# A change to a kernel

A Trainium2 kernel in raw Bass. Each change is traced through the code before it is run; then its result is given, and at the end why.

## The inputs

From the reference program:

~~~python
D_MODEL = 1024
BATCH = 1
SEQ = 256
DEPTH = 2
N_A = DEPTH // 2
N_B = DEPTH - N_A
HEAD_DIM = 64
MIX_WIDTH = D_MODEL
MEM_HEADS = 4
MEM_WIDTH = MEM_HEADS * HEAD_DIM
MEM_LEN = 256
CONV_CH = MIX_WIDTH - MEM_WIDTH
CONV_K = 3
NSA_HEADS = CONV_CH // HEAD_DIM
NSA_KV_GROUPS = 2
NSA_HPG = NSA_HEADS // NSA_KV_GROUPS
N_BRANCH = 3
NSA_Q_WIDTH = NSA_HEADS * HEAD_DIM
NSA_GATE_WIDTH = NSA_HEADS * N_BRANCH
CMP_LEN = 32
CMP_STRIDE = 16
CMP_HIDDEN = 256
SEL_BLOCK = 64
SEL_TOPK = 16
N_LOCAL_SEL = 2
WINDOW = 512
Q_BLOCK = 128
REL_BUCKETS = 32
REL_MAX_DIST = 1024
FF_DIM = 4 * D_MODEL
EPS = 1e-6
NEG = -1e30
FORCE_SCORE = 1e4
DEPTH_2 = 1
CHUNK = 64
NORM_EPS = 1e-6
RWKV_HEAD = 64
RWKV_WIDTH = D_MODEL
RWKV_HEADS = RWKV_WIDTH // RWKV_HEAD
DECAY_LORA = 64
AAA_LORA = 64
GATE_LORA = 128
RWKV_GN_EPS = 64e-5
RWKV_SPLITS = (RWKV_WIDTH, 2 * RWKV_WIDTH, 3 * RWKV_WIDTH, 3 * RWKV_WIDTH + DECAY_LORA, 3 * RWKV_WIDTH + DECAY_LORA + AAA_LORA)
SSD_WIDTH = 2 * D_MODEL
def setup_inputs(seed=0):
    out = dict(first_inputs(seed))
    for name, value in second_inputs(seed + 1).items():
        if name != "x":
            out[name + "_2"] = value
    return out
def setup_inputs(seed=0):
    import zlib
    import numpy as np
    out = dict(_drawn_inputs(seed))
    spreads = {}
    factors = {'b_q_gain': 5.214,
     'k_gain': 3.906,
     'mem_norm': 4.303,
     'mem_q_gain': 8.0,
     'mem_k_gain': 4.683,
     'b_gate_2': 3.558,
     'rwkv_w_decay_2': 4.713,
     'rwkv_k_k_2': 8.729,
     'rwkv_ln_g_2': 5.847,
     'rwkv_ln_b_2': 8.0,
     'ssd_norm_g_2': 3.428,
     'b_router_group_2': 38.469,
     'b_router_expert_2': 42.945,
     'cmp_pos': 2.811,
     'rwkv_r_k_2': 4.353,
     'ffn_norm_g_2': 4.361}
    for name, (base, spread) in spreads.items():
        noise = np.random.default_rng([zlib.crc32(name.encode()), seed]).standard_normal(out[name].shape)
        drawn = base * np.exp(spread * noise) if base else spread * noise
        out[name] = jnp.asarray(drawn.astype(out[name].dtype))
    for name, factor in factors.items():
        out[name] = (out[name] * factor).astype(out[name].dtype)
    return out
~~~

## The kernel

This version passes the check below. Parts that the changes do not touch are left out, as marked.

~~~python
from contextlib import ExitStack, contextmanager
import numpy as np
import concourse.bass as bass
from concourse import mybir
F32 = mybir.dt.float32
F32R = mybir.dt.float32r
BF16 = mybir.dt.bfloat16
I32 = mybir.dt.int32
ALU = mybir.AluOpType
ACT = mybir.ActivationFunctionType
AX = mybir.AxisListType
P = 128
S = 256
NT = S // P
D = 1024
KD = D // P
HD = 64
NEG = -1e30
EPS = 1e-6
CONV_CH = 768
NH = CONV_CH // HD
G = 2
HPG = NH // G
MW = 256
MH = MW // HD
M = 256
FF = 4096
NBK = 32
CMP_L, CMP_S = 32, 16
NC = S // CMP_S - 1
CMP_H = 256
RW = 1024
RH = RW // HD
RC = RW // P
LORA = 64
R_COLS = 3 * RW + 2 * LORA + P
SW = 2048
SH = SW // HD
SG = 4
SN = 128
XBC = SW + 2 * SG * SN
KAPPA = float(np.exp(-0.5))
GN_EPS = 64e-5
NE, NG, EPG, DE = 32, 4, 8, 512
RING = 4
SLOTS = 128
FAR = 1024.0
UC = 512
# ... lines 49 to 53 left out
def constants():
# ... lines 55 to 60 left out
    level = []
    for b in (1, 2, 4, 8, 16, 32, 64):
        blk = i // b
# ... lines 64 to 70 stand in the diff
    parts["headsel"] = np.arange(2)[None, :] == (i // HD)[:, None]
    parts["cmp_rows"] = (i[:, None] + P * np.arange(NT)[None, :]) >= CMP_L - 1
    parts["desc4"] = np.broadcast_to(4.0 - np.arange(4), (P, 4))
# ... lines 74 to 82 left out
    return np.concatenate([np.asarray(v, np.float32) for v in parts.values()], 1), at
class Chain:
    def __init__(self, eng, sem):
        self.eng, self.sem, self.n = eng, sem, 0
# ... lines 87 to 92 left out
    pe.matmul(dst, left[0], right[0], start=start, stop=False, skip_group_check=inside)
    pe.matmul(dst, left[0], right[1], start=False, stop=False, skip_group_check=inside)
    return pe.matmul(dst, left[1], right[0], start=False, stop=stop, skip_group_check=inside)
class Stream:
    def __init__(self, slots, sems):
        self.slots, self.sems = slots, sems
        self.src = []
        self.need = {}
        self.done = {}
        self.issued = 0
    def count(self):
        loads = [0] * RING
        for n, src in enumerate(self.src):
# ... lines 106 to 109 left out
        _, kc, cols = self.src[n]
# ... lines 111 to 114 left out
    def load(self, sp, n):
        src, kc, cols = self.src[n]
        before = [u for u in range(n - RING, -1, -RING) if self.src[u] is not None][:1]
        if before and before[0] in self.done:
            sp.wait_ge(*self.done[before[0]])
# ... lines 120 to 125 left out
def program(nc, a, out, at, dumps=()):
    with ExitStack() as ctx:
        seen = {}
        def sb(name, shape, dt=F32, on=None):
            seen[name] = seen.get(name, 0) + 1
            name = name if seen[name] == 1 else f"{name}_{seen[name]}"
            return (on or ctx).enter_context(nc.sbuf_tensor(name, shape, dt))
        used, cooling = [], []
        def sem(name):
            used.append(nc.alloc_semaphore(name=f"{name}_{len(seen)}_{len(used)}"))
            return used[-1]
# ... lines 137 to 149 left out
        ps = ctx.enter_context(nc.psum_tensor("ps", [P, 8, 512], F32))
# ... lines 151 to 155 left out
        def c_(name):
            lo, hi = at[name]
            return const[:, lo:hi]
        ident = c_("ident")
# ... lines 160 to 165 left out
                    def _(sp):
                        sp.dma_start(dd, t[tuple(slice(None) for _ in t.shape)]).then_inc(ds, 16)
                        sp.wait_ge(ds, 16)
        stream = Stream(slots, [ctx.enter_context(nc.semaphore(f"weights_landed_{s}")) for s in range(RING)])
# ... lines 170 to 178 left out
        def columns(w, c0, c1, rows=D):
# ... lines 180 to 218 left out
        def stage(name, n_jobs, produce, consume, on_vector=lambda j: j % 2 == 0, uses=(), loads=()):
# ... lines 220 to 236 left out
                def _(dve):
                    chain = Chain(dve, chain_v)
                    for j in range(n_jobs):
                        if on_vector(j):
                            dve.wait_ge(full, j + 1)
                            consume(dve, j, bank(j), chain, True).then_inc(free_v, 1)
                @block.scalar
                def _(act):
                    chain = Chain(act, chain_a)
                    for j in range(n_jobs):
                        if not on_vector(j):
                            act.wait_ge(full, j + 1)
                            consume(act, j, bank(j), chain, False).then_inc(free_a, 1)
# ... lines 250 to 257 left out
        def split_stage(name, units, consume, src, pair=None, depth=3, on_vector=lambda j: j % 2 == 0, loads=(),
                        act_then=None, dve_then=None):
# ... lines 260 to 382 left out
                        def empty(j):
                            if on_vector(j):
                                dve.wait_ge(full, j + 1)
                                consume(dve, j, bank(j), chain, True).then_inc(free_v, 1)
# ... lines 387 to 402 left out
        def token_products(u0, n_units, width=UC):
            return [(u0 + n, 0, [(n * NT + t, "token", 0, width, t, True, True) for t in range(NT)])
                    for n in range(n_units)]
        def copy(eng, vector, dst, src):
            return eng.tensor_copy(dst, src) if vector else eng.activation(dst, src, ACT.Copy)
        def feature_chunk(pe, u, c0, width, dst, src=None):
# ... lines 409 to 412 left out
        def token_tile(pe, u, c0, width, t, dst, src=None, first=True, last=True):
# ... lines 414 to 451 left out
        for name, _, n in gain_rows:
# ... lines 453 to 463 left out
        cmp2 = sb("cmp_w2", [P, 2, 2, HD], on=first)
        mem_kT = sb("mem_kT", [P, 2, MW // P, M], on=first)
        mem_v = sb("mem_v", [P, 2, M // P, MW], on=first)
# ... lines 467 to 471 left out
                def _(sp):
                    sp.wait_ge(x_landed, 16)
                    sp.wait_ge(bias_out, 16)
# ... lines 475 to 480 left out
                def _(pool):
                    pool.memset(rows[:, :, :], 0.0).then_inc(cleared, 1)
# ... lines 483 to 532 left out
        def norm(name, src, outs, scaled=None):
# ... lines 534 to 587 left out
        def head_norm(name, items, copies=()):
            sums, means, roots, scale = (sem(f"{name}_{s}") for s in ("squares", "means", "roots", "scale"))
            with meeting() as block:
                @block.scalar
                def _(act):
                    for dst, src, sq, st, g, k in items:
                        act.activation(sq, src, ACT.Square).then_inc(sums, 1)
# ... lines 595 to 598 left out
                def _(dve):
                    for n, (dst, src, sq, st, g, k) in enumerate(items):
                        dve.wait_ge(sums, n + 1)
                        dve.tensor_reduce(st[:, 0], sq, AX.X, ALU.add).then_inc(means, 1)
# ... lines 603 to 608 left out
                    for n, (dst, src, sq, st, g, k) in enumerate(items):
                        shape = list(src.shape)
                        dve.wait_ge(roots, n + 1)
                        dve.reciprocal(st[:, 0], st[:, 1]).then_inc(scale, 1)
                        dve.wait_ge(scale, at + 1)
                        dve.tensor_tensor(sq, src, st[:, 0].unsqueeze(3).broadcast_to(shape), ALU.mult)\
                            .then_inc(scale, 1)
                        dve.wait_ge(scale, at + 2)
# ... lines 617 to 619 left out
        def heads(v):
            return v.rearrange("p t (h d) -> p t h d", d=HD)
        def memory(memT):
            with ExitStack() as on:
                kv = sb("mem_kv", [P, 2, NT, 2 * MW], on=on)
# ... lines 625 to 627 left out
                def produce(pe, j, bank):
                    layer, t = divmod(j, NT)
# ... lines 630 to 640 left out
                def turn(pe, j, bank):
                    layer, pair = divmod(j, MW // P)
                    for t in range(NT):
                        mm = pe.transpose(bank[:, t * P:(t + 1) * P], kn[:, layer, t, pair * P:(pair + 1) * P], ident)
# ... lines 645 to 791 stand in the diff
                dst = x[:, t, half * UC:(half + 1) * UC]
                return eng.tensor_tensor(dst, dst, bank, ALU.add)
            split_stage(name, token_products(u0, 2), consume, src, on_vector=lambda j: True, depth=2)
        def turn_into(name, src, chunks, dst, dst0=0, scale=None):
# ... lines 796 to 806 left out
        def turn_into_pair(name, src, chunks, pair, scale=None):
            turned, led, left = sem(name + "_turned"), sem(name + "_hi"), sem(name + "_lo")
            with meeting() as block:
                @block.tensor
                def _(pe):
                    for c in range(chunks):
                        if c >= 8:
                            pe.wait_ge(left, c - 7)
                        for t in range(NT):
                            mm = pe.transpose(ps[:, c % 8, t * P:(t + 1) * P], src[:, t, c * P:(c + 1) * P], ident)
                        mm.then_inc(turned, 1)
                @block.scalar
                def _(act):
                    for c in range(chunks):
                        act.wait_ge(turned, c + 1)
                        act.activation(pair[0][:, c, :], ps[:, c % 8, 0:S], ACT.Copy, scale=scale(c) if scale else 1.0)\
                            .then_inc(led, 1)
                @block.vector
                def _(dve):
                    for c in range(chunks):
                        dve.wait_ge(led, c + 1)
                        dve.scalar_tensor_tensor(pair[1][:, c, :], ps[:, c % 8, 0:S], scale(c) if scale else 1.0,
                                                 pair[0][:, c, :].bitcast(F32), ALU.mult, ALU.subtract)\
                            .then_inc(left, 1)
# ... lines 831 to 834 left out
        def mlp(layer, h_pair):
# ... lines 836 to 844 left out
            ups, rect, squared, hid_hi, hid_lo, downs, closed, w_hi, w_lo = \
                (sem(f"mlp{layer}_{s}") for s in ("ups", "rectified", "squared", "hid_hi", "hid_lo", "downs",
# ... lines 847 to 965 left out
        def conv_layer():
            with ExitStack() as on:
# ... lines 968 to 970 left out
                cat = sb("cat", [P, KD, S], on=on)
# ... lines 972 to 981 left out
                with meeting() as block:
                    @block.vector
                    def _(dve):
# ... lines 985 to 1000 left out
                            n += nconv
                            dve.wait_ge(conv_step, n)
# ... lines 1003 to 1034 stand in the diff
                pair = sb("cmp_pairs", [P, 2, G, S], on=on2)
                flat = sb("cmp_flat", [P, 2, CMP_L // 2, G * NC], on=on2)
                u0 = unit["kv"]
# ... lines 1038 to 1079 left out
                stage("cmp1", 2, mlp1, lambda eng, j, bank, chain, vector:
                      eng.activation(hidden[:, j, :], bank[0:G * NC, 0:CMP_H], ACT.Gelu_apprx_tanh),
                      on_vector=lambda j: False, uses={u1: 0, u1 + 1: 1})
# ... lines 1083 to 1091 left out
                kc = sb("cmp_k", [NC, 1, G, HD], on=on2)
                dup = sb("kn_dup", [P, 2, NT, G, 2, HD], on=on2)
                cdup = sb("kc_dup", [NC, G, 2, HD], on=on2)
                def mlp2(pe, j, bank):
                    for g in range(G):
                        for k in range(2):
# ... lines 1098 to 1107 stand in the diff
                          st[0:NC, 2, :, 0:1], gain("k_gain", 0)[0:NC, :], 1.0)]
                for b in range(2):
                    src = heads(kv[:, :, 2 * b * P:(2 * b + 1) * P])
# ... lines 1111 to 1124 left out
                    return mm
                def take_keys(eng, j, bank, chain, vector):
                    if j == 2 * G:
# ... lines 1128 to 1134 stand in the diff
                dist = sb("dist_bias", [P, NH, 3 * P], on=on)
                q = sb("nsa_q", [P, NT, CONV_CH], on=on)
# ... lines 1137 to 1144 stand in the diff
                with ExitStack() as on2:
                    qn = sb("nsa_qn", [P, NT, CONV_CH], on=on2)
                    sq = sb("nsa_sq", [P, NT, CONV_CH], on=on2)
                    st = sb("nsa_st", [P, 2, NT, NH], on=on2)
                    def produce(pe, j, bank):
                        part, t = divmod(j, NT)
                        width = stream.src[u0 + part][2]
# ... lines 1152 to 1154 left out
                    def consume(eng, j, bank, chain, vector):
                        part, t = divmod(j, NT)
# ... lines 1157 to 1162 left out
                        return eng.activation(mq[:, t, :], bank[:, 0:MW], ACT.Copy)
                    stage("b_in", 3 * NT, produce, consume, on_vector=lambda j: False,
                          loads=[(dist[:, :, :], bass.AP(dist_row.tensor, 0, [[1, P], [512, NH], [1, 3 * P]]))],
# ... lines 1166 to 1196 stand in the diff
                lora = sb("rw_lora", [P, 2, S], on=on)
                v = sb("rw_v", [P, RC, S], on=on)
                r = sb("rw_r", [P, RC, S], on=on)
                k = sb("rw_kraw", [P, RC, S], on=on)
                u0 = unit["rwkv"]
                with ExitStack() as on2:
                    shifted = sb("rw_shifted", [P, 2, S + 1], on=on2)
                    raw = lambda j: (r, k, v, lora)[j // RC][:, j % RC, :]
                    def consume(eng, j, bank, chain, vector):
                        if j == 0:
                            chain(eng.memset(shifted[:, :, 0:1], 0.0))
                        sh = shifted[:, j % 2]
# ... lines 1209 to 1219 left out
                with ExitStack() as on2:
# ... lines 1221 to 1223 left out
                    sums = sb("rw_sums", [P, RC, NT, P + 1], on=on2)
# ... lines 1225 to 1228 left out
                        def _(sp):
                            sp.dma_start(w_da[0:LORA, :], a["rwkv_w_decay_2"][0]).then_inc(landed, 16)
                            sp.dma_start(w_da[LORA:P, :], a["rwkv_w_a_2"][0]).then_inc(landed, 16)
                            sp.wait_ge(landed, 32)
                        @block.scalar
                        def _(act):
                            act.activation(lora[0:LORA, 0, :], lora[0:LORA, 0, :], ACT.Tanh)
                            act.activation(lora[:, 1, :], lora[:, 1, :], ACT.Sigmoid)
                        @block.vector
                        def _(dve):
                            for c in range(RC):
                                dve.tensor_scalar(kk[:, c, :], k[:, c, :], col("k_k", c), None, ALU.mult)
# ... lines 1241 to 1253 left out
                        def _(act):
                            act.activation(flat(tmp), flat(kk), ACT.Square).then_inc(squares, 1)
                            for b in range(4):
                                act.wait_ge(lengths, b + 1)
                                act.activation(flat(tmp)[:, b * 512:(b + 1) * 512], ps[:, b], ACT.Sqrt).then_inc(roots, 1)
                        @block.tensor
                        def _(pe):
                            pe.wait_ge(squares, 1)
                            for b in range(4):
                                pe.matmul(ps[:, b], c_("headones"), flat(tmp)[:, b * 512:(b + 1) * 512],
                                          start=True, stop=True).then_inc(lengths, 1)
# ... lines 1265 to 1321 left out
                        def _(dve):
                            dve.tensor_copy(flat(kk), flat(dec))
# ... lines 1324 to 1339 left out
                def take(eng, j, bank, chain, vector):
                    if j == 8:
                        return copy(eng, vector, bonus[:, :, :], bank[:, 0:NT * RH].rearrange("p (t h) -> p t h", t=NT))
                    return copy(eng, vector, turns[j // 2][2][:, (j % 2) * 512:(j % 2 + 1) * 512], bank)
# ... lines 1344 to 1453 left out
                def _(pe):
                    for n, (c, p, s) in enumerate(order):
                        if n >= 2:
                            pe.wait_ge(taken, n - 1)
                        products(pe, c, p, s).then_inc(made, 1)
# ... lines 1459 to 1483 left out
                    def _(sp):
                        sp.dma_start(w_g[:, :], a["rwkv_w_g_2"][0]).then_inc(landed, 16)
                        sp.dma_start(ln[:, 0, :], everywhere(a["rwkv_ln_g_2"], RW)).then_inc(landed, 16)
                        sp.dma_start(ln[:, 1, :], everywhere(a["rwkv_ln_b_2"], RW)).then_inc(landed, 16)
# ... lines 1488 to 1762 left out
        def project(name, u0, src, dst, parts=1, pair=None, depth=3, loads=()):
# ... lines 1764 to 1832 left out
                    def _(act):
                        act.wait_ge(asked, 1)
                        act.activation(t4[:, :, :], t4[:, :, :], ACT.Exp).then_inc(acted, 1)
                        act.wait_ge(asked, 2)
                        act.activation(pr[:, :, :], pr[:, :, :], ACT.Exp).then_inc(acted, 1)
# ... lines 1838 to 1897 left out
                    def _(act):
                        act.wait_ge(split, 1)
                        act.activation(h_tok[0][:, :, :], scaled[:, :, :], ACT.Copy).then_inc(split, 1)
                        act.wait_ge(split, 3)
                        act.activation(h_tok[1][:, :, :], scaled[:, :, :], ACT.Copy).then_inc(split, 1)
# ... lines 1903 to 1932 left out
                    def _(sp):
                        sp.wait_ge(taken, 3)
                        sp.dma_start(gate_row, rows[:, :, :]).then_inc(stored, 16)
                        sp.wait_ge(stored, 16)
# ... lines 1937 to 2340 left out
            mem = sb("mem", [P, NT, D], on=on)
            hb = sb("dist_rows", [NH, 512], on=on)
            with ExitStack() as on2:
                rows = sb("rows", [P, 3, P], on=on2)
# ... lines 2345 to 2414 left out
~~~

## The check

Each version is built for the chip and then run in the instruction-level simulator with its race detector on. The run must end, and the outputs must be finite and agree with the reference within bounds. A version can fail by a data race, a semaphore race, a deadlock, NaN or inf, wrong values, a read of memory that it has not written, or a refusal by the build. The simulator fills memory that was never written with NaN and refuses most reads of bytes that still belong to an earlier tile.

## Change 1, to the kernel above

~~~diff
--- before.py
+++ after.py
@@ -64,7 +64,7 @@
         lower = (blk[:, None] // 2 == blk[None, :] // 2) & (blk[:, None] % 2 == 1) & (blk[None, :] % 2 == 0)
         level.append(lower.T if b == 1 else lower)
     parts["levels"] = np.concatenate(level, 1)
-    y = 255 - np.arange(512)
+    y = np.arange(512) - 255
     hot = np.zeros((P, 512))
     hot[np.where(y >= 0, bucket_of(y), NBK), np.arange(512)] = 1
     parts["hot"] = hot
@@ -645,147 +645,198 @@
                     return mm
                 stage("mem_turn", 2 * MW // P, turn,
                       lambda eng, j, bank, chain, vector: copy(eng, vector, mem_kT[:, j // 2, j % 2, :], bank[:, 0:M]))
-        def attention(name, groups, sums):
-            items = []
-            for g, grp in enumerate(groups):
-                for h0 in range(0, len(grp["heads"]), grp["per"]):
-                    hs = grp["heads"][h0:h0 + grp["per"]]
-                    items.append((g, h0, hs, h0 + grp["per"] >= len(grp["heads"])))
+        def attention(name, items, cat, cT=None):
             n = len(items)
-            logits, top, probs, turned, turned_taken, given, combined = \
-                (sem(f"{name}_{s}") for s in ("logits", "top", "probs", "turned", "turned_taken", "given", "combined"))
-            chain_sem = sem(name + "_chain")
-            exps = [0]
-            for g, h0, hs, last in items:
-                exps.append(exps[-1] + len(hs))
+            scored, added, topped, exped, scaled, turned, taken, given, emptied, chain_sem = \
+                (sem(f"{name}_{s}") for s in ("scored", "added", "topped", "exped", "scaled", "turned", "taken",
+                                              "given", "emptied", "chain"))
+            emptied_before, given_after, added_after = [0] * (n + 1), [0] * (n + 1), [0] * (n + 1)
+            for i, it in enumerate(items):
+                emptied_before[i + 1] = emptied_before[i] + len(it["empty"])
+                given_after[i + 1] = given_after[i] + bool(it["values"])
+                added_after[i + 1] = added_after[i] + (it["kind"] != "mem")
+            small = any(it["kind"] == "c" for it in items)
             with ExitStack() as on:
-                nmax = sb(name + "_nmax", [P, 2, 4], on=on)
-                probs_sb = sb(name + "_probs", [P, 2, 512], on=on)
-                pT = sb(name + "_pT", [P, 2, 4 * P], on=on)
-                coef = sb(name + "_coef", [P, 2, 12], on=on)
-                part = sb(name + "_part", [P, CONV_CH], on=on)
-                def bank_l(i):
-                    return ps[:, i % 2]
-                def bank_t(i):
-                    return ps[:, 2 + i % 2]
-                def bank_o(g):
-                    return ps[:, 4 + 2 * (g % 2):6 + 2 * (g % 2)].rearrange("p b n -> p (b n)")
+                probs = sb(name + "_probs", [P, 2, 2 * 512], on=on)
+                pT = sb(name + "_pT", [P, 2, 8 * P], on=on)
+                top = sb(name + "_top", [P, 2, 2 * NH], on=on)
+                sums = sb(name + "_sums", [P, 2, 2 * NH], on=on)
+                coef = sb(name + "_coef", [P, 2, 2 * NH], on=on)
+                if small:
+                    padded = sb(name + "_padded", [P, NT, NH, 32], on=on)
+                    logit = sb(name + "_logit", [P, NT, NH * NC], on=on)
+                def logits_of(i):
+                    return ps[:, 2 * (i % 2):2 * (i % 2) + 2]
+                def turn_banks():
+                    return ps[:, 4:6].rearrange("p b c -> p (b c)")
+                def out_bank(o):
+                    return ps[:, 6 + o]
+                def segments(buf, i):
+                    it = items[i]
+                    return buf[:, i % 2, 0:2 * it["per"]]
+                def packed(i):
+                    it = items[i]
+                    return probs[:, i % 2, 0:2 * it["per"] * it["keys"]]
                 with meeting() as block:
                     @block.tensor
                     def _(pe):
                         def scores(i):
-                            g, h0, hs, last = items[i]
-                            grp = groups[g]
-                            nk = sum(grp["keys"])
+                            it = items[i]
                             if i >= 2:
-                                pe.wait_ge(probs, exps[i - 1])
-                            for n_h, h in enumerate(hs):
-                                dst = bank_l(i)[:, n_h * nk:(n_h + 1) * nk]
-                                bias = grp["bias"](h) if grp["bias"] else None
-                                mm = pe.matmul(dst, grp["q"](h), grp["k"](h), start=True, stop=bias is None)
-                                if bias is not None:
-                                    mm = pe.matmul(dst, c_("flip"), bias, start=False, stop=True)
-                            mm.then_inc(logits, 1)
+                                if items[i - 2]["kind"] == "mem":
+                                    pe.wait_ge(exped, i - 1)
+                                else:
+                                    pe.wait_ge(added, added_after[i - 1])
+                            for parity, c0, width, left, right in it["scores"]:
+                                mm = pe.matmul(logits_of(i)[:, parity, c0:c0 + width], left, right, start=True, stop=True)
+                            mm.then_inc(scored, 1)
                         def turn(i):
-                            g, h0, hs, last = items[i]
-                            grp = groups[g]
-                            nk = sum(grp["keys"])
-                            pe.wait_ge(probs, exps[i + 1])
-                            if i >= 2:
-                                pe.wait_ge(turned_taken, i - 1)
-                            b = 0
-                            for n_h in range(len(hs)):
-                                k0 = 0
-                                for w in grp["keys"]:
-                                    lo = n_h * nk + k0
-                                    mm = pe.transpose(bank_t(i)[0:w, b * P:(b + 1) * P],
-                                                      probs_sb[:, i % 2, lo:lo + w], ident)
-                                    k0 += w
-                                    b += 1
+                            it = items[i]
+                            pe.wait_ge(scaled, i + 1)
+                            if i:
+                                pe.wait_ge(taken, i)
+                            if it["kind"] == "c":
+                                src = padded[:, it["t"]].rearrange("p h w -> p (h w)")
+                                blocks = NH // 4
+                            else:
+                                src, blocks = packed(i), 8
+                            for b in range(blocks):
+                                mm = pe.transpose(turn_banks()[:, b * P:(b + 1) * P], src[:, b * P:(b + 1) * P], ident)
                             mm.then_inc(turned, 1)
                         def values(i):
-                            g, h0, hs, last = items[i]
-                            grp = groups[g]
-                            pe.wait_ge(turned_taken, i + 1)
-                            if h0 == 0 and g >= 2:
-                                pe.wait_ge(combined, g - 1)
-                            b = 0
-                            for n_h, h in enumerate(hs):
-                                at_h = h * HD
-                                for kt, w in enumerate(grp["keys"]):
-                                    mm = pe.matmul(bank_o(g)[:, at_h:at_h + HD], pT[0:w, i % 2, b * P:(b + 1) * P],
-                                                   grp["v"](h, kt), start=(kt == 0), stop=(kt == len(grp["keys"]) - 1))
-                                    b += 1
+                            it = items[i]
+                            if not it["values"]:
+                                return
+                            pe.wait_ge(taken, i + 1)
+                            if emptied_before[i]:
+                                pe.wait_ge(emptied, emptied_before[i])
+                            for chunk, parity, v, (where, b), begin, end in it["values"]:
+                                dst = out_bank(chunk // 4)[parity * HD:(parity + 1) * HD, (chunk % 4) * P:(chunk % 4 + 1) * P]
+                                p_t = cT[:, it["t"], b * P:(b + 1) * P] if where == "c" else pT[:, i % 2, b * P:(b + 1) * P]
+                                mm = pe.matmul(dst, v, p_t, start=begin, stop=end)
                             mm.then_inc(given, 1)
-                        scores(0)
+                        for i in range(min(2, n)):
+                            scores(i)
                         for i in range(n):
-                            if i + 1 < n:
-                                scores(i + 1)
                             turn(i)
-                            if i:
-                                values(i - 1)
-                        values(n - 1)
+                            if i + 2 < n:
+                                scores(i + 2)
+                            values(i)
                     @block.vector
                     def _(dve):
                         chain = Chain(dve, chain_sem)
                         def maxima(i):
-                            g, h0, hs, last = items[i]
-                            nk = sum(groups[g]["keys"])
-                            dve.wait_ge(logits, i + 1)
+                            it = items[i]
+                            w = it["per"] * it["keys"]
+                            dve.wait_ge(scored, i + 1)
                             if i >= 2:
-                                dve.wait_ge(probs, exps[i - 1])
-                            dve.tensor_reduce(nmax[:, i % 2, 0:len(hs)],
-                                              bank_l(i)[:, 0:len(hs) * nk].rearrange("p (h k) -> p h k", k=nk),
-                                              AX.X, ALU.max, negate=True).then_inc(top, 1)
+                                dve.wait_ge(turned, i - 1)
+                            if it["kind"] == "c":
+                                l4 = logit[:, it["t"], :].rearrange("p (a k c) -> p a k c", a=2, c=NC)
+                                dve.tensor_tensor(l4, logits_of(i)[:, :, 0:w].rearrange("p a (k c) -> p a k c", c=NC),
+                                                  it["bias"], ALU.add).then_inc(added, 1)
+                                dve.wait_ge(added, added_after[i + 1])
+                                l3 = logit[:, it["t"], :].rearrange("p (h c) -> p h c", c=NC)
+                                chain(dve.tensor_reduce(segments(top, i), l3, AX.X, ALU.max))
+                                dve.tensor_tensor(l3, l3, segments(top, i).unsqueeze(2).broadcast_to([P, NH, NC]),
+                                                  ALU.subtract).then_inc(topped, 1)
+                                return
+                            if it["kind"] == "mem":
+                                dve.tensor_reduce(segments(top, i).rearrange("p (a k) -> p a k", a=2),
+                                                  logits_of(i).rearrange("p a (k c) -> p a k c", c=it["keys"]),
+                                                  AX.X, ALU.max, negate=True).then_inc(topped, 1)
+                                return
+                            for parity in range(2):
+                                for k in range(it["per"] // 2):
+                                    lo = k * 2 * it["keys"]
+                                    last = dve.tensor_tensor(
+                                        packed(i)[:, parity * w + lo:parity * w + lo + 2 * it["keys"]]
+                                        .rearrange("p (b c) -> p b c", b=2),
+                                        logits_of(i)[:, parity, lo:lo + 2 * it["keys"]].rearrange("p (b c) -> p b c", b=2),
+                                        it["bias"](parity, k).unsqueeze(1).broadcast_to([P, 2, it["keys"]]), ALU.add)
+                            last.then_inc(added, 1)
+                            dve.wait_ge(added, added_after[i + 1])
+                            dve.tensor_reduce(segments(top, i), packed(i).rearrange("p (s c) -> p s c", c=it["keys"]),
+                                              AX.X, ALU.max, negate=True).then_inc(topped, 1)
+                        def scale(i):
+                            it = items[i]
+                            dve.wait_ge(exped, i + 1)
+                            total, k = segments(sums, i), segments(coef, i)
+                            if it["kind"] == "c":
+                                mine = padded[:, it["t"], :, 0:NC]
+                                chain(dve.tensor_reduce(total, mine, AX.X, ALU.add))
+                            chain(dve.reciprocal(k, total))
+                            for of in it["factors"]:
+                                kv = k.rearrange("p (a k b) -> p a k b", a=2, b=2) if it["kind"] == "sw" else k
+                                chain(dve.tensor_tensor(kv, kv, of, ALU.mult))
+                            if it["kind"] == "c":
+                                dve.tensor_tensor(mine, mine, k.unsqueeze(2).broadcast_to([P, NH, NC]), ALU.mult)\
+                                    .then_inc(scaled, 1)
+                                return
+                            v = packed(i).rearrange("p (s c) -> p s c", c=it["keys"])
+                            dve.tensor_tensor(v, v, k.unsqueeze(2).broadcast_to([P, 2 * it["per"], it["keys"]]), ALU.mult)\
+                                .then_inc(scaled, 1)
                         def take(i):
-                            g, h0, hs, last = items[i]
-                            w, nb = max(groups[g]["keys"]), len(hs) * len(groups[g]["keys"])
+                            it = items[i]
+                            if it["taker"] != "vector":
+                                return
                             dve.wait_ge(turned, i + 1)
+                            if i >= 2 and given_after[i - 1]:
+                                dve.wait_ge(given, given_after[i - 1])
+                            dst = cT[:, it["t"], :] if it["kind"] == "c" else pT[:, i % 2, :]
+                            dve.tensor_copy(dst, turn_banks()[:, 0:dst.shape[1]]).then_inc(taken, 1)
+                        if small:
+                            dve.memset(padded[:, :, :, :], 0.0)
+                        for i in range(n + 1):
+                            if i < n:
+                                maxima(i)
+                            if i:
+                                scale(i - 1)
+                                take(i - 1)
+                    @block.scalar
+                    def _(act):
+                        def exps(i):
+                            it = items[i]
+                            act.wait_ge(topped, i + 1)
+                            if it["kind"] == "c":
+                                act.activation(padded[:, it["t"], :, 0:NC].rearrange("p (k a) c -> p a k c", a=2),
+                                               logit[:, it["t"], :].rearrange("p (a k c) -> p a k c", a=2, c=NC), ACT.Exp)\
+                                    .then_inc(exped, 1)
+                                return
                             if i >= 2:
-                                dve.wait_ge(given, i - 1)
-                            dve.tensor_copy(pT[0:w, i % 2, 0:nb * P], bank_t(i)[0:w, 0:nb * P])\
-                                .then_inc(turned_taken, 1)
-                        def combine(g, i):
-                            grp = groups[g]
-                            nh = len(grp["heads"])
-                            dve.wait_ge(probs, exps[i + 1])
-                            k = coef[:, g % 2, 0:nh]
-                            chain(dve.reciprocal(k, sums[:, grp["slot"], 0:nh]))
-                            for m in grp["factors"]:
-                                chain(dve.tensor_tensor(k, k, m, ALU.mult))
-                            dve.wait_ge(given, i + 1)
-                            o = bank_o(g)[:, 0:nh * HD].rearrange("p (h d) -> p h d", d=HD)
-                            kb = k.unsqueeze(2).broadcast_to([P, nh, HD])
-                            dst = grp["out"]
-                            if grp["add"]:
-                                pv = part[:, 0:nh * HD].rearrange("p (h d) -> p h d", d=HD)
-                                chain(dve.tensor_tensor(pv, o, kb, ALU.mult))
-                                if g:
-                                    dve.wait_ge(combined, g)
-                                dve.tensor_tensor(dst, dst, pv, ALU.add).then_inc(combined, 1)
-                            else:
-                                dve.tensor_tensor(dst, o, kb, ALU.mult).then_inc(combined, 1)
+                                act.wait_ge(turned, i - 1)
+                            for s in range(2 * it["per"]):
+                                lo = s * it["keys"]
+                                src = packed(i)[:, lo:lo + it["keys"]]
+                                if it["kind"] == "mem":
+                                    parity, k = divmod(s, it["per"])
+                                    src = logits_of(i)[:, parity, k * it["keys"]:(k + 1) * it["keys"]]
+                                last = act.activation(packed(i)[:, lo:lo + it["keys"]], src, ACT.Exp,
+                                                      bias=segments(top, i)[:, s:s + 1],
+                                                      accum_out=segments(sums, i)[:, s:s + 1])
+                            last.then_inc(exped, 1)
+                        def take(i):
+                            it = items[i]
+                            if it["taker"] == "vector":
+                                return
+                            act.wait_ge(turned, i + 1)
+                            if i >= 2 and given_after[i - 1]:
+                                act.wait_ge(given, given_after[i - 1])
+                            act.activation(pT[:, i % 2, :], turn_banks(), ACT.Copy).then_inc(taken, 1)
+                        def empty(i):
+                            it = items[i]
+                            for o, c0, c1 in it["empty"]:
+                                act.wait_ge(given, given_after[i + 1])
+                                act.activation(cat[:, 4 * o + c0:4 * o + c1, it["t"] * P:(it["t"] + 1) * P],
+                                               out_bank(o)[:, c0 * P:c1 * P].rearrange("p (k s) -> p k s", s=P), ACT.Copy)\
+                                    .then_inc(emptied, 1)
                         for i in range(n + 2):
                             if i < n:
-                                maxima(i)
+                                exps(i)
                             if 1 <= i <= n:
                                 take(i - 1)
-                            if i >= 2 and items[i - 2][3]:
-                                combine(items[i - 2][0], i - 2)
-                    @block.scalar
-                    def _(act):
-                        for i in range(n):
-                            g, h0, hs, last = items[i]
-                            nk = sum(groups[g]["keys"])
-                            act.wait_ge(top, i + 1)
                             if i >= 2:
-                                act.wait_ge(turned, i - 1)
-                            for n_h, h in enumerate(hs):
-                                act.activation(probs_sb[:, i % 2, n_h * nk:(n_h + 1) * nk],
-                                               bank_l(i)[:, n_h * nk:(n_h + 1) * nk], ACT.Exp,
-                                               bias=nmax[:, i % 2, n_h:n_h + 1],
-                                               accum_out=sums[:, groups[g]["slot"], h:h + 1])\
-                                    .then_inc(probs, 1)
+                                empty(i - 2)
         def add_projection(name, u0, src):
             def consume(eng, j, bank, chain, vector):
                 half, t = divmod(j, NT)
@@ -1003,32 +1054,34 @@
                         dve.tensor_tensor(cat[:, 0:nconv, :], gb, gu, ALU.mult)
                 memory_attention(0, q, cat, nconv)
                 add_projection("out0", unit["out0"], cat)
-        def memory_attention(layer, q, cat, chunk0, more=None, more_norms=(), gates=None):
+        def memory_queries(layer, q, qT):
             with ExitStack() as on:
                 qn = sb("mq_n", [P, NT, MW], on=on)
                 sq = sb("mq_sq", [P, NT, MW], on=on)
                 st = sb("mq_st", [P, 2, NT, MH], on=on)
-                qT = sb("mq_T", [P, MW // P, S], on=on)
-                ym = sb("ym", [P, NT, MW], on=on)
-                sums = sb("mq_sums", [P, NT, MH], on=on)
                 head_norm(f"mq{layer}", [([heads(qn)], heads(q), heads(sq), st,
                                           gain("mem_q_gain", layer * HD), HD ** -0.5)])
                 turn_into(f"mq_turn{layer}", qn, MW // P, qT)
-                groups = []
-                for t in range(NT):
-                    groups.append(dict(
-                        heads=[0, 2, 1, 3], per=2, keys=[P, P], bias=None, slot=t, factors=[], add=False,
-                        q=lambda h, t=t: qT[(h % 2) * HD:(h % 2 + 1) * HD, h // 2, t * P:(t + 1) * P],
-                        k=lambda h: mem_kT[(h % 2) * HD:(h % 2 + 1) * HD, layer, h // 2, :],
-                        v=lambda h, kt: mem_v[:, layer, kt, h * HD:(h + 1) * HD],
-                        out=ym[:, t, :].rearrange("p (h d) -> p h d", d=HD)))
-                attention(f"mem_attn{layer}", groups, sums)
-                turn_into(f"ym_turn{layer}", ym, MW // P, cat, chunk0)
+        def memory_item(layer, t, qT, chunk0, empty):
+            rows = lambda parity: slice(parity * HD, (parity + 1) * HD)
+            return dict(
+                kind="mem", t=t, per=2, keys=M, factors=[], taker="scalar",
+                scores=[(a_, k * M, M, qT[rows(a_), k, t * P:(t + 1) * P], mem_kT[rows(a_), layer, k, :])
+                        for k in range(2) for a_ in range(2)],
+                values=[(chunk0 + k, a_, mem_v[:, layer, kt, (2 * k + a_) * HD:(2 * k + a_ + 1) * HD],
+                         ("p", a_ * 4 + k * 2 + kt), kt == 0, kt == NT - 1)
+                        for k in range(2) for kt in range(NT) for a_ in range(2)],
+                empty=empty)
+        def memory_attention(layer, q, cat, chunk0):
+            with ExitStack() as on:
+                qT = sb("mq_T", [P, MW // P, S], on=on)
+                memory_queries(layer, q, qT)
+                attention(f"mem_attn{layer}", [memory_item(layer, t, qT, chunk0, [(1, 2, 4)]) for t in range(NT)], cat)
         def shared_buffers(on):
             return dict(
-                kT={b: sb(f"{b}_kT", [P, G, S], on=on) for b in ("s", "w")},
+                kT=sb("sw_kT", [P, G, 2, S], on=on),
                 v={b: sb(f"{b}_v", [P, NT, G * HD], on=on) for b in ("s", "w")},
-                kcT=sb("c_kT", [P, G, NC], on=on), vc=sb("c_v", [NC, G, HD], on=on))
+                kcT=sb("c_kT", [P, G, NC], on=on), vc=sb("c_v", [P, G, 4, HD], on=on))
         def shared_kv(sh, hkv):
             with ExitStack() as on2:
                 kv = sb("kv_rest", [P, NT, 4 * G * HD], on=on2)
@@ -1098,10 +1151,15 @@
                             mm = pe.matmul(bank[0:NC, g * HD:(g + 1) * HD], hiddenT[:, j, k, g * NC:(g + 1) * NC],
                                            cmp2[:, j, k, :], start=(k == 0), stop=(k == 1))
                     return mm
-                stage("cmp2", 2, mlp2, lambda eng, j, bank, chain, vector:
-                      eng.tensor_copy(kc[:, 0] if j == 0 else sh["vc"][:, :, :],
-                                      bank[0:NC, 0:G * HD].rearrange("p (g d) -> p g d", g=G)),
-                      on_vector=lambda j: True)
+                def take2(eng, j, bank, chain, vector):
+                    made = bank[0:NC, 0:G * HD].rearrange("p (g d) -> p g d", g=G)
+                    if j == 0:
+                        chain(eng.memset(sh["vc"][:, :, :, :], 0.0))
+                        return eng.tensor_copy(kc[:, 0], made)
+                    for i in range(4):
+                        last = eng.tensor_copy(sh["vc"][32 * i:32 * i + NC, :, i, :], made)
+                    return last
+                stage("cmp2", 2, mlp2, take2, on_vector=lambda j: True)
                 sq = sb("kn_sq", [P, 3, NT, G, HD], on=on2)
                 st = sb("kn_st", [P, 3, 2, NT, G], on=on2)
                 items = [([cdup[:, :, w].unsqueeze(1) for w in range(2)], kc[:, :, :, :], sq[0:NC, 2, 0:1],
@@ -1128,7 +1186,7 @@
                         return copy(eng, vector, sh["kcT"][:, :, :],
                                     bank[:, 0:G * P].rearrange("p (g n) -> p g n", g=G)[:, :, 0:NC])
                     b, g = divmod(j, G)
-                    return copy(eng, vector, sh["kT"]["sw"[b]][:, g, :], bank[:, 0:S])
+                    return copy(eng, vector, sh["kT"][:, g, b, :], bank[:, 0:S])
                 stage("kn_turn", 2 * G + 1, turn_keys, take_keys)
         def nsa_layer(sh):
             with ExitStack() as on:
@@ -1137,8 +1195,6 @@
                 gates = sb("nsa_gates", [P, NT, NH, 3], on=on)
                 mq = sb("nsa_mq", [P, NT, MW], on=on)
                 qT = sb("nsa_qT", [P, NH // 2, S], on=on)
-                y = sb("nsa_y", [P, NT, CONV_CH], on=on)
-                sums = sb("nsa_sums", [P, 3 * NT, NH], on=on)
                 cat = sb("cat", [P, KD, S], on=on)
                 u0 = unit["b_in"]
                 rest = CONV_CH - UC
@@ -1166,31 +1222,52 @@
                           uses={u0 + i: i * NT + 1 for i in range(3)})
                     head_norm("nsa_q", [([heads(qn)], heads(q), heads(sq), st, gain("q_gain"), HD ** -0.5)])
                     turn_into("nsa_qturn", qn, NH // 2, qT)
-                groups = []
+                mqT = sb("mq_T", [P, MW // P, S], on=on)
+                memory_queries(1, mq, mqT)
+                cT = sb("nsa_cT", [P, NT, NH // 4 * P], on=on)
+                rows = lambda parity: slice(parity * HD, (parity + 1) * HD)
+                queries = lambda t, h: qT[rows(h % 2), h // 2, t * P:(t + 1) * P]
+                falling = lambda top, n, step=1: slice(top, top - n * step if top - n * step >= 0 else None, -step)
+                by_parity = lambda v: v.rearrange("p (k a) c -> p a k c", a=2)
+                items = []
                 for t in range(NT):
-                    yt = y[:, t, :].rearrange("p (h d) -> p h d", d=HD)
-                    x0 = P * (1 - t)
-                    for n, b in enumerate(("c", "s", "w")):
-                        grp = dict(
-                            heads=[*range(0, NH, 2), *range(1, NH, 2)], slot=t * 3 + n, out=yt, add=n > 0,
-                            q=lambda h, t=t: qT[(h % 2) * HD:(h % 2 + 1) * HD, h // 2, t * P:(t + 1) * P],
-                            factors=[gates[:, t, :, n]])
-                        if b == "c":
-                            grp["factors"].append(c_("cmp_rows")[:, t:t + 1].broadcast_to([P, NH]))
-                            grp.update(per=3, keys=[NC],
-                                       k=lambda h: sh["kcT"][(h % 2) * HD:(h % 2 + 1) * HD, h // HPG, :],
-                                       v=lambda h, kt: sh["vc"][:, h // HPG, :],
-                                       bias=lambda h, x0=x0: dist[:, h, x0 + CMP_L - 1:x0 + CMP_L + (NC - 1) * CMP_S:CMP_S])
-                        else:
-                            nk = (t + 1) * P
-                            grp.update(per=3 - t, keys=[P] * (t + 1),
-                                       k=lambda h, b=b, nk=nk: sh["kT"][b][(h % 2) * HD:(h % 2 + 1) * HD, h // HPG, 0:nk],
-                                       v=lambda h, kt, b=b: sh["v"][b][:, kt, (h // HPG) * HD:(h // HPG + 1) * HD],
-                                       bias=lambda h, x0=x0, nk=nk: dist[:, h, x0:x0 + nk])
-                        groups.append(grp)
-                attention("nsa", groups, sums)
-                turn_into("nsa_yturn", y, CONV_CH // P, cat)
-                memory_attention(1, mq, cat, CONV_CH // P)
+                    x0 = 255 + t * P - (CMP_L - 1)
+                    items.append(dict(
+                        kind="c", t=t, per=NH // 2, keys=NC, taker="vector", empty=[], values=[],
+                        scores=[(a_, k * NC, NC, queries(t, 2 * k + a_), sh["kcT"][rows(a_), (2 * k) // HPG, :])
+                                for k in range(NH // 2) for a_ in range(2)],
+                        bias=by_parity(dist[:, :, falling(x0, NC, CMP_S)]),
+                        factors=[gates[:, t, :, 0], c_("cmp_rows")[:, t:t + 1].broadcast_to([P, NH])]))
+                for t in range(NT):
+                    nk = (t + 1) * P
+                    pairs = NT - t
+                    items.append(memory_item(1, t, mqT, CONV_CH // P, []))
+                    for k0 in range(0, NH // 2, pairs):
+                        blocks = 4 // pairs
+                        values = []
+                        for k in range(pairs):
+                            chunk = k0 + k
+                            g = 2 * chunk // HPG
+                            for a_ in range(2):
+                                h = 2 * chunk + a_
+                                values.append((chunk, a_, sh["vc"][:, g, h % 4, :], ("c", h // 4), True, False))
+                            for n_b, b in enumerate(("s", "w")):
+                                for kt in range(t + 1):
+                                    for a_ in range(2):
+                                        values.append((chunk, a_, sh["v"][b][:, kt, g * HD:(g + 1) * HD],
+                                                       ("p", a_ * 4 + k * blocks + n_b * (t + 1) + kt), False,
+                                                       n_b == 1 and kt == t))
+                        done = k0 + pairs
+                        items.append(dict(
+                            kind="sw", t=t, per=2 * pairs, keys=nk, taker="scalar" if t else "vector", values=values,
+                            scores=[(a_, k * 2 * nk, 2 * nk, queries(t, 2 * (k0 + k) + a_),
+                                     sh["kT"][rows(a_), 2 * (k0 + k) // HPG, :, 0:nk])
+                                    for k in range(pairs) for a_ in range(2)],
+                            bias=lambda parity, k, k0=k0, t=t, nk=nk:
+                                dist[:, 2 * (k0 + k) + parity, falling(255 + t * P, nk)],
+                            factors=[by_parity(gates[:, t, 2 * k0:2 * (k0 + pairs), 1:3])],
+                            empty=[(0, 0, 4)] * (done == 4) + [(1, 0, 4)] * (done == NH // 2)))
+                attention("nsa", items, cat, cT)
                 add_projection("out1", unit["out1"], cat)
         def rwkv(ya):
             with ExitStack() as on:
~~~

### Trace

1. Hunks in order.
   - `y` becomes `np.arange(512) - 255`, which changes `hot` and the distance rows.
   - `attention` is rewritten. Logits use banks 0-3, transposes 4-5 and outputs 6-7. New semaphores are `scored`, `added`, `topped`, `exped`, `scaled`, `turned`, `taken`, `given`, `emptied`.
   - `memory_attention` splits into `memory_queries` and `memory_item`.
   - `shared_buffers` merges `kT` into `[P, G, 2, S]` and widens `vc` to `[P, G, 4, HD]`.
   - `take2` fills `vc`, and `take_keys` writes `kT[:, g, b, :]`.
   - `nsa_layer` drops `y` and `sums`, and adds `mqT`, `cT` and 13 items.

2. Do the distances still agree without `flip`? The load gives `dist[p,h,x] = row[h, p+x]`, now the bias at distance p+x-255. Query tP+p with key c needs x = 255+tP-c. `falling(255, 128)` is x 255..128, and `falling(383, 256)` is 383..128, inside the 384 columns. Compressed key c ends at 16c+31, so x = 224+tP-16c. At t=0, `224-240` is negative, so the stop is None and x runs 224..0 in 15 elements. At t=1 it runs 352..128. The highest row index is 127+383 = 510 < 512. The values match.

3. Layout of logits.
   - A c item has 6·15 = 90 columns in each of two banks.
   - For sw at t=0, `pairs=2` and width 256 at c0 0 and 256 fill 512 columns. At t=1 one score has width 512.
   - Memory scores are 2·256 columns.
   - Parity 0 reads partitions 0-63 and parity 1 reads 64-127, which are different row tiles. Each parity has its own bank, so the row-tile bank rule of the Trainium skill's "PSUM — Partial Sum Buffer" is respected.
   - The right operand `[64, 2, nk]` against a flat destination names the same number of columns. At t=0 its middle dim steps by 256, and that stays within the partition.

4. Segment order. sw segments are (parity, k, branch), `by_parity(gates[..., 1:3])` is the same `[P,2,pairs,2]`, and kT index 0 is "s". The transpose block is `a_*4 + k*blocks + n_b*(t+1)+kt`. At t=0 blocks=2 gives 0..3 per parity, and at t=1 blocks=4 gives 0..3. For memory, `a_*4+k*2+kt` matches segment s = 2a+k at offset 256s. In c, the logits are parity-major for the maximum and subtraction, then `padded` is written through `(k a)` into natural head order, where gates and `cmp_rows` apply. Each consumer sees its producer's order.

5. Does `cT` meet `vc` with unwritten rows? `padded` is zeroed first by `dve.memset(padded...)`. ACT's write follows `topped`, which a later DVE instruction raises. Block b holds heads 4b..4b+3 at partitions 32i+c. `vc` is memset under `chain`, then copy i writes partitions 32i..32i+14 at slot i. The product with slot h%4 selects head h, and the other rows multiply by zeros. All 128 rows of both are written.

6. Accumulation flags. Per chunk, the c product has begin True for each parity, then s and w accumulate, ending at `n_b == 1 and kt == t`. By the skill's PSUM page, `first_mm` clears bits over bank × quadrants, not data. Parities occupy quadrants 0-1 and 2-3, so the second start cannot clear the first. Chunks complete one after another, and memory chunks 6, 7 in bank 7 are finished before chunk 4 starts there. The flags hold.

7. Start of NSA. PE issues scores(0), scores(1), then turn(0) on scaled≥1. DVE runs maxima(0), maxima(1), scale(0), take(0), with maxima(1) needing scored 2, already issued. scores(2) waits added≥1 and scores(3) waits added≥2. Item 2 is memory, so scores(4) waits exped≥3, which exps(2) supplies after topped 3. No circle in the first trips.

8. Middle trips. sw items at t=0 are 3, 4, 5; item 4 empties bank 6 and item 5 bank 7. values(5) waits emptied≥1. ACT trip 6 is exps(6), then empty(4) on given≥3. exps(6) needs maxima(6), which needs scored 7, issued after turn(4). values(6) waits taken≥7 and emptied≥2; ACT trip 7 is exps(7), take(6), empty(5). scores(7) was issued after turn(5), so exps(7) is reachable. It advances.

9. End. n=13. values(11) waits emptied≥3 from item 10; ACT trip 12 is exps(12), take(11), empty(10), needing scored 13 (issued after turn(10)), turned 12 and given for item 10, all earlier on PE. empty(12) runs in ACT trip 14, the last of `range(n + 2)`. Layer 0 has two memory items: values(1) waits emptied≥1, raised in ACT trip 2 after take(1). It ends.

10. Could `taken`, raised by two engines, be a semaphore race? take(i) follows turned≥i+1, and turn(i) follows taken≥i. Increment i+1 is causally after increment i whichever engine makes it, so the wait value is unambiguous. `emptied` is ACT only; `scaled`, `topped` and `added` are DVE only.

11. Buffer reuse.
   - Packed slot i%2 is rewritten by DVE or ACT after turned≥i-1, when turn(i-2) has read it.
   - `pT` slot i%2 is rewritten after given_after[i-1], which counts items through i-2; take(4) waits given≥1 for item 2.
   - The turn banks wait taken≥i.
   - Logit banks are freed by `added`, or by `exped` for memory, where ACT reads PSUM last.
   - `top`, `sums` and `coef` reuse follows turned≥i-1, behind scale(i-2).
   - Same-engine reads after writes go through `chain` or `added`. The added wait names the last add, and DVE is strict FIFO by the skill's "TensorE: Matmul & The Clock Gate".

12. Legality. One PSUM input per DVE instruction, fp32 throughout; engine patterns have at most three free dims; output partitions start at 0 or 64, copies at 0/32/64/96. The negative steps on `dist` are ordinary access-pattern steps, though the slice code is not printed. Space: probs and pT grow 4 KiB each, padded+logit add about 4.4, cT 3, vc 1.5 and mqT 2, against 6 for y and 3 for part removed. Net growth is small and the total cannot be formed.

13. No fault follows from the printed lines. The riskiest new access is `values` writing bank 7 while ACT still drains it; `pe.wait_ge(emptied, emptied_before[i])` closes it. What remains is builder acceptance of the reversed slices and the rank-3 matmul operand. The forecast is a pass.

Verdict before the run: it passes the check (chance of passing: 79 in 100).

### Result

The version passed the check. It also gave the right result on a Trainium2 chip.

## Why change 1 passed

A near version failed with a data race:

~~~text
RaceCondition: Single-core race (core 0)
WRITE(nsa_logit) without proper synchronization with prior op READ(nsa_logit) which is Activation instruction #192, but this WRITE is only synchronized with Activation instructions through #191.
Prior Instruction I-3476 : ACT Activation wait:S[nsa_topped_78_2]>=1 out=[dt.float32@nsa_padded_set:[[768, 128], [32, 2], [64, 6], [1, 15]]] in=[dt.float32@nsa_logit_set:[[180, 128], [1, 180]], 0, 1, 0] func=ActivationFunctionType.Exp  update:S[nsa_exped_78_3]++1
[cut]
~~~

From that version to this one (the hunks that bear on the fault; 4 others are left out):

~~~diff
--- before.py
+++ after.py
@@ -664,5 +665,5 @@
                 if small:
                     padded = sb(name + "_padded", [P, NT, NH, 32], on=on)
-                    logit = sb(name + "_logit", [P, NH * NC], on=on)
+                    logit = sb(name + "_logit", [P, NT, NH * NC], on=on)
                 def logits_of(i):
                     return ps[:, 2 * (i % 2):2 * (i % 2) + 2]
@@ -729,9 +733,9 @@
                                 dve.wait_ge(turned, i - 1)
                             if it["kind"] == "c":
-                                l4 = logit[:, :].rearrange("p (a k c) -> p a k c", a=2, c=NC)
+                                l4 = logit[:, it["t"], :].rearrange("p (a k c) -> p a k c", a=2, c=NC)
                                 dve.tensor_tensor(l4, logits_of(i)[:, :, 0:w].rearrange("p a (k c) -> p a k c", c=NC),
                                                   it["bias"], ALU.add).then_inc(added, 1)
-                                dve.wait_ge(added, i + 1)
-                                l3 = logit[:, :].rearrange("p (h c) -> p h c", c=NC)
+                                dve.wait_ge(added, added_after[i + 1])
+                                l3 = logit[:, it["t"], :].rearrange("p (h c) -> p h c", c=NC)
                                 chain(dve.tensor_reduce(segments(top, i), l3, AX.X, ALU.max))
                                 dve.tensor_tensor(l3, l3, segments(top, i).unsqueeze(2).broadcast_to([P, NH, NC]),
@@ -799,5 +801,5 @@
                             if it["kind"] == "c":
                                 act.activation(padded[:, it["t"], :, 0:NC].rearrange("p (k a) c -> p a k c", a=2),
-                                               logit[:, :].rearrange("p (a k c) -> p a k c", a=2, c=NC), ACT.Exp)\
+                                               logit[:, it["t"], :].rearrange("p (a k c) -> p a k c", a=2, c=NC), ACT.Exp)\
                                     .then_inc(exped, 1)
                                 return
~~~

The easiest place to break is the reuse of `logit` by the two compressed items. The vector queue runs `maxima(0)`, then `maxima(1)`, and only then `scale(0)`, whose `dve.wait_ge(exped, i + 1)` is its first wait on the exponentials. For i=1, `maxima` waits only on `scored` before its bias add, because the wait on `turned` needs `i >= 2`; the wait on `added` comes after that add. Nothing therefore orders the bias add of item 1 after the `Exp` read of item 0.

What keeps this right is `logit = sb(name + "_logit", [P, NT, NH * NC], on=on)`, indexed by `it["t"]` in both `maxima` and `exps`. Items 0 and 1 have t=0 and t=1, so each slot is written for one item only.

The near version had `[P, NH * NC]`. Its message names a write of `nsa_logit` against the read by I-3476, which waits `S[nsa_topped_78_2]>=1` and is thus `exps(0)`. The writer is cut off; it is likely the `tensor_tensor` of `maxima(1)` that raises `added`. The deciding rule is the message's: a write needs synchronization with the prior read on another engine. The two-slot buffer removes the shared bytes. The reported pass on the chip is for this version; no chip result is shown for the near version.

The trace in hindsight. The forecast was right. Steps 7 to 9 settle progress and step 11 the reuse of the doubled buffers, but step 11 never lists `logit`, the buffer on which the near version raced. Step 7 recorded the needed order, `maxima(0), maxima(1), scale(0)`, without asking what the second overwrites. Step 1 is false in "New semaphores are": `turned` and `given` were already names in the old `attention`. The counts recomputed in steps 2, 8, 9, 11 and 12 agree with the code. Step 12 rested on unprinted slice handling for negative steps, and step 13 left that and the rank-3 matmul operand open; the pass settles both.

To carry over. When a software-pipelined loop lets the producer run one item ahead, check every scratch buffer between two engines for either a slot per item in flight or a wait on the last reader, including small buffers used by only one kind of item.
